# A change to a kernel

A Trainium2 kernel in raw Bass for eight cores. Each change is traced through the code before it is run; then its result is given, and at the end why.

## The inputs

From the reference program:

~~~python
D_MODEL = 1024
BATCH = 8
SEQ = 2048
DEPTH = 2
GRID_W = 64
CTX_LEN = 256
NORM_EPS = 1e-6
ROPE_BASE = 10000.0
RW_HEADS = 6
RW_HEAD_DIM = 64
RW_WIDTH = RW_HEADS * RW_HEAD_DIM
RW_DECAY_LORA = 64
RW_ICLR_LORA = 64
RW_GATE_LORA = 128
RW_GN_EPS = 64e-5
RW_IN = 3 * RW_WIDTH + 2 * RW_DECAY_LORA + 2 * RW_ICLR_LORA + RW_GATE_LORA
RW_SPLITS = (RW_WIDTH, 2 * RW_WIDTH, 3 * RW_WIDTH, 3 * RW_WIDTH + 2 * RW_DECAY_LORA,
             3 * RW_WIDTH + 2 * RW_DECAY_LORA + 2 * RW_ICLR_LORA)
HY_WIDTH = 256
HY_ORDER = 2
HY_SHORT_K = 3
HY_EMB_DIM = 33
HY_FILTER_HIDDEN = 64
HY_DECAY_TARGET = 1e-2
HY_FAST_DECAY = 0.3
HY_SLOW_DECAY = 1.5
HY_IN = (HY_ORDER + 1) * HY_WIDTH
NA_HEADS = 6
NA_HEAD_DIM = 64
NA_WIDTH = NA_HEADS * NA_HEAD_DIM
NA_WIN_ROWS = 8
NA_WIN_COLS = 16
NA_IN = 3 * NA_WIDTH
N_BRANCH = 3
GATE_IN = N_BRANCH * D_MODEL
P_IN = RW_IN + HY_IN + NA_IN + GATE_IN
IN_SPLITS = (RW_IN, RW_IN + HY_IN, RW_IN + HY_IN + NA_IN)
FF_DENSE = 2816
N_EXPERTS = 8
~~~

The reference program's inputs, by name, type and shape, before any split over the cores:

~~~text
x: float32 [8, 2048, 1024]
c: float32 [8, 1024]
ctx: float32 [8, 256, 1024]
c_ctx: float32 [1024]
ada_w: float32 [2, 1024, 6144]
ada_b: float32 [2, 6144]
norm1_g: float32 [2, 1024]
norm2_g: float32 [2, 1024]
w_in: float32 [2, 1024, 6528]
rw_shift: float32 [2, 2, 1536]
rw_w0: float32 [2, 2, 384]
rw_w2: float32 [2, 2, 64, 384]
rw_a0: float32 [2, 2, 384]
rw_a2: float32 [2, 2, 64, 384]
rw_g2: float32 [2, 128, 384]
rw_kk: float32 [2, 384]
rw_ka: float32 [2, 384]
rw_rk: float32 [2, 6, 64]
rw_gn_g: float32 [2, 384]
rw_gn_b: float32 [2, 384]
hy_conv_w: float32 [2, 3, 768]
hy_conv_b: float32 [2, 768]
hy_f_w1: float32 [2, 33, 64]
hy_f_b1: float32 [2, 64]
hy_f_w2: float32 [2, 64, 64]
hy_f_b2: float32 [2, 64]
hy_f_w3: float32 [2, 64, 1024]
hy_f_freq: float32 [2, 64]
hy_skip: float32 [2, 2, 256]
na_q_gain: float32 [2, 64]
na_k_gain: float32 [2, 64]
na_rpb: float32 [2, 6, 15, 31]
w_br_rw: float32 [2, 384, 1024]
w_br_hy: float32 [2, 256, 1024]
w_br_na: float32 [2, 384, 1024]
w_out: float32 [2, 1024, 1024]
ff_w1: float32 [1, 1024, 2816]
ff_w3: float32 [1, 1024, 2816]
ff_w2: float32 [1, 2816, 1024]
moe_router: float32 [1, 1024, 8]
moe_w1: float32 [1, 8, 1024, 3584]
moe_w3: float32 [1, 8, 1024, 3584]
moe_w2: float32 [1, 8, 3584, 1024]
~~~

## The kernel

This version passes the check below. Parts that the changes do not touch are left out, as marked.

~~~python
import math
from contextlib import ExitStack
import numpy as np
import ml_dtypes
import concourse.bass as bass
import concourse.mybir as mybir
from concourse.bass_utils import run_bass_kernel_spmd
F32 = mybir.dt.float32
BF16 = mybir.dt.bfloat16
I32 = mybir.dt.int32
ALU = mybir.AluOpType
AF = mybir.ActivationFunctionType
AX = mybir.AxisListType
D = 1024
SEQ = 2048
LC = 256
T = LC + SEQ
NT = T // 128
DEPTH = 2
GRID_W = 64
RW_W = 384
RW_IN = 1536
HY_W = 256
HY_IN = 768
NA_W = 384
NA_IN = 1152
P_IN = 6528
TOKC = P_IN - RW_IN
FF_DENSE = 2816
FF_EXPERT = 3584
NE = 8
NFB = FF_EXPERT // 512
# ... lines 33 to 40 stand in the diff
UROWS = T + 4
def urow(t):
    return 1 + t if t < LC else 3 + t
class Dep:
    __slots__ = ("w", "r")
    def __init__(self):
        self.w = None
        self.r = {}
class Locks:
    def __init__(self, items):
        self.free = list(items)
    def take(self):
        while not self.free:
            yield
        return self.free.pop(0)
    def give(self, x):
        self.free.append(x)
class Emitter:
    EPOCH = 24000
    def __init__(self, nc):
        self.nc = nc
        self.engs = {"pe": nc.tensor, "act": nc.scalar, "dve": nc.vector, "pool": nc.gpsimd, "sp": nc.sync}
        self.sems = {}
        self.epoch = {}
        self.cnt = {}
        for e in ("pe", "act", "dve", "pool"):
            self.epoch[e] = 0
            self.cnt[e] = 0
            self.sems[(e, 0)] = nc.alloc_semaphore(f"s_{e}_0")
# ... lines 70 to 103 left out
    def op(self, e, fn, reads=(), writes=()):
# ... lines 105 to 121 left out
    def group(self, fns, reads=(), writes=()):
# ... lines 123 to 142 left out
    def dma(self, q, out, in_, reads=(), writes=(), **kw):
        self._wait(q, self._collect(q, reads, writes))
        slot = self.dslot[q]
        self.dslot[q] += 1
        n = len(self.dsems[q])
        key = self.dsems[q][slot % n]
        use = slot // n
        if use > 0:
            self._wait(q, [(key, 16 * use)])
        ins = self.engs[q].dma_start(out=out, in_=in_, **kw)
        ins.then_inc(self.sems[key], 16)
        ev = (key, 16 * (use + 1))
        self.dlast[key] = ev[1]
        for d in reads:
            d.r[key] = ev[1]
        for d in writes:
            d.w = ev
            d.r = {}
        self.n_ins += 1
        return ins
    def idma(self, out, oi, in_, ii, reads=(), writes=()):
# ... lines 164 to 172 left out
        off = lambda a: None if a is None else bass.IndirectOffsetOnAxis(ap=a, axis=0)
        ins = self.engs[q].indirect_dma_start(out, off(oi), in_, off(ii))
# ... lines 175 to 209 left out
def host_constants():
# ... lines 211 to 255 left out
    for blk in range(4):
        for i in range(16):
            Pm[blk * 32 + i, blk * 32 + 16 + i] = -1.0
            Pm[blk * 32 + 16 + i, blk * 32 + i] = 1.0
# ... lines 260 to 285 left out
    c["mo_wi"] = np.ascontiguousarray(np.tile((np.arange(128)[:, None, None] + 128 * np.arange(NFB)[None, None, :]).astype(np.float32), (1, NSLOT, 1)))
    c["mo_j"] = np.ascontiguousarray(np.tile(np.arange(NSLOT, dtype=np.float32)[None, :], (128, 1)))
# ... lines 288 to 298 left out
def row_bc(ap_row, nparts=128):
    return bass.AP(ap_row.tensor, ap_row.offset, [[0, nparts]] + [list(x) for x in ap_row.ap[1:]])
class Builder:
    def __init__(self, layers=(0, 1), taps=(), inject=()):
        self.nc = nc = bass.Bass("TRN2", target_bir_lowering=False)
        self.em = Emitter(nc)
# ... lines 305 to 310 left out
        self.psall = nc.alloc_psum_tensor("psall", [128, 4096], F32)
# ... lines 312 to 315 left out
    def inp(self, name, shape, dtype=F32):
        a = self.nc.dram_tensor(name, list(shape), dtype, kind="ExternalInput").ap()
        self.I[name] = a
        return a
    def out(self, name, shape, dtype=F32):
        a = self.nc.dram_tensor(name, list(shape), dtype, kind="ExternalOutput").ap()
        self.outs[name] = a
        return a
    def scratch(self, name, shape, dtype=F32):
        return self.nc.dram_tensor(name, list(shape), dtype).ap()
    def sb(self, st, name, shape, dtype=F32):
        self.uid += 1
        return st.enter_context(self.nc.sbuf_tensor(f"{name}_{self.uid}", list(shape), dtype))
# ... lines 329 to 332 left out
    def load_const(self, st, name, dtype=F32, q="sp"):
        a = self.I[name]
        t = self.sb(st, name, list(a.shape), dtype)
# ... lines 336 to 338 left out
    def load_bc(self, st, name, row_ap, n, nparts=128):
# ... lines 340 to 343 left out
    def declare(self):
# ... lines 345 to 362 left out
        self.inp("moe_router", [1, D, NE])
        self.inp("moe_w1", [1, NE, D, FF_EXPERT]); self.inp("moe_w3", [1, NE, D, FF_EXPERT])
        self.inp("moe_w2", [1, NE, FF_EXPERT, D])
        hc = host_constants()
        for k, v in hc.items():
            self.inp(k, list(v.shape), BF16 if v.dtype == ml_dtypes.bfloat16 else F32)
# ... lines 369 to 372 left out
        self.xres = self.scratch("xres", [T, D])
# ... lines 374 to 378 left out
        self.w13c = self.scratch("w13c", [NE, NFB, 128, 2, 8, 512], BF16)
        self.w2c = self.scratch("w2c", [NE, NFB, 128, 4, D], BF16)
        self.hsort = self.scratch("hsort", [NROW, D], BF16)
        self.ysort = self.scratch("ysort", [NROW, D])
# ... lines 383 to 389 left out
    def tap(self, name, src_ap, shape, reads=()):
        if name in self.taps:
            o = self.out("tap_" + name, shape)
            self.em.dma("sp", o, src_ap, reads=list(reads))
    def res_rows(self, t):
        if self.xres_valid:
            return self.xres[t * 128:(t + 1) * 128, :]
# ... lines 397 to 401 left out
        st = self.gst
# ... lines 403 to 407 left out
        em = self.em
# ... lines 409 to 437 left out
        em = self.em
# ... lines 439 to 448 left out
        for S_, dS, _, _ in AB.values():
            self.em.op("dve", lambda e, S_=S_: e.scalar_tensor_tensor(S_[:], S_[:], 1.0, G, ALU.add, ALU.mult), reads=[dS, self.d_modv] + dG, writes=[dS])
    def rms_steps(self, X, dX, hm, dhm, hb, dhb, s0, s1, ds, A_, dA):
        em = self.em
# ... lines 453 to 458 left out
        em = self.em
# ... lines 460 to 466 left out
        em.group([lambda e, k=k: e.transpose(pb[:, k * 128:(k + 1) * 128], hb[:, k * 128:(k + 1) * 128], self.ident_b[:]) for k in range(8)],
                 reads=[dhb, self.d_ident_b], writes=[dp])
# ... lines 469 to 472 left out
    def stepper(self, makers, depth):
        state = {"active": [], "i": 0, "done": 0}
        def advance(n):
            while state["done"] < min(n, len(makers)):
                if len(state["active"]) < depth and state["i"] < len(makers):
                    state["active"].append(makers[state["i"]]()); state["i"] += 1
                for g in list(state["active"]):
# ... lines 480 to 488 left out
    def head(self, li):
        em = self.em
        with ExitStack() as st:
            P = self.dense_bufs(st)
            blks, load = self.proj_blocks(li, P)
            NX, N = 8, 4
            xt = [self.sb(st, f"xt{i}", [128, D]) for i in range(NX)]; dxt = [Dep() for _ in range(NX)]
            g = self.sb(st, "gn", [128, D]); dg = Dep()
            def ldx(t):
                em.dma("sp", xt[t % NX][:], self.res_rows(t), writes=[dxt[t % NX]])
            for t in range(NX):
                ldx(t)
# ... lines 501 to 510 left out
            def gen(t):
                b, x = t % N, t % NX
                yield from self.norm_steps(t, xt[x][:], dxt[x], hm[b][:], dhm[b], hb[b][:], dhb[b], ss[:, 2 * t:2 * t + 1], ss[:, 2 * t + 1:2 * t + 2], dss[t], AB[1 if t < 2 else 0], P["hT"], P["dhT"][t], psf)
                if t + NX < NT:
                    ldx(t + NX)
# ... lines 516 to 527 left out
    def proj_in(self, li, P, og, dog, ensure, blks, load):
        em = self.em
# ... lines 530 to 533 left out
        for bi, (c0, cn, kind) in enumerate(blks):
# ... lines 535 to 558 left out
            else:
                for t in range(NT):
# ... lines 561 to 566 left out
                    elif oi % 2:
# ... lines 568 to 574 left out
    def merge(self, li, last, st, post, singles, pairs, pre=None):
        em = self.em
        tiles = list(range(2, NT)) if last else list(range(NT))
# ... lines 578 to 596 left out
        psf, prf, inb = Locks(singles), Locks(pairs), Locks([0, 1, 2])
        def tile_gen(i, t):
# ... lines 599 to 602 left out
            m, dm, xt, dxt, mb, dmb = m_[b4], dm_[b4], xt_[b4], dxt_[b4], mb_[b4], dmb_[b4]
# ... lines 604 to 610 left out
            em.dma("act", xt[:], self.res_rows(t), reads=[self.dx[t]], writes=[dxt])
# ... lines 612 to 620 left out
            for br, (k0, k1) in enumerate(((0, 3), (3, 5), (5, 8))):
                pk = yield from prf.take()
                pr, dpr = self.psall[:, pk * 512:pk * 512 + 1024], [self.psd[pk], self.psd[pk + 1]]
                em.group([lambda e, k=k, nb=nb, pr=pr, k0=k0, k1=k1: e.matmul(pr[:, nb * 512:(nb + 1) * 512], ycT[:, k, :], wbr[:, k, nb * 512:(nb + 1) * 512], start=(k == k0), stop=(k == k1 - 1)) for nb in range(2) for k in range(k0, k1)],
                         reads=[dycT, dwbr[br]], writes=dpr)
                em.op("dve", lambda e, pr=pr, br=br: e.tensor_tensor(g[:, br, :], pr, g[:, br, :], ALU.mult), reads=dpr + [dg[br]], writes=[dg[br]])
                prf.give(pk)
# ... lines 628 to 642 left out
            pk = yield from prf.take()
            pr, dpr = self.psall[:, pk * 512:pk * 512 + 1024], [self.psd[pk], self.psd[pk + 1]]
            em.group([lambda e, k=k, nb=nb: e.matmul(pr[:, nb * 512:(nb + 1) * 512], mT[:, k, :], wo[:, k, nb * 512:(nb + 1) * 512], start=(k == 0), stop=(k == 7)) for nb in range(2) for k in range(8)],
                     reads=[dmT, dwo], writes=dpr)
            em.op("dve", lambda e: e.tensor_tensor(m[:], pr, Gt[:], ALU.mult), reads=dpr + [dG, self.d_modv], writes=[dm])
            prf.give(pk)
            em.op("dve", lambda e: e.tensor_tensor(xt[:], m[:], xt[:], ALU.add), reads=[dm, dxt], writes=[dxt])
            yield
            yield from post(i, t, xt[:], dxt, m[:], dm, mb[:], dmb, psf)
            em.dma("sp", self.xres[r0:r0 + 128, :], xt[:], reads=[dxt], writes=[self.dx[t]])
# ... lines 653 to 655 left out
    def mid(self, li):
        em = self.em
        FF, FB = FF_DENSE, 256
        nblk = FF // FB
        with ExitStack() as st:
# ... lines 661 to 668 left out
                em.dma("pool", W[b][:, 0, :, :], w1v[:, :, fb * FB:(fb + 1) * FB], writes=[P["dwx"][b]])
                em.dma("pool", W[b][:, 1, :, :], w3v[:, :, fb * FB:(fb + 1) * FB], writes=[P["dwx"][b]])
            with ExitStack() as s1:
                AB = self.load_ab(s1, li, 2, True)
                ss = self.sb(s1, "ss", [128, 2 * NT]); dss = [Dep() for _ in range(NT)]
                self.scale_ab(AB, li, 2, hT[:, 0, 0:2 * D].bitcast(F32), dhT)
                def post(i, t, X, dX, m, dm, mb, dmb, psf):
                    yield from self.norm_steps(t, X, dX, m, dm, mb, dmb, ss[:, 2 * t:2 * t + 1], ss[:, 2 * t + 1:2 * t + 2], dss[t], AB[1 if t < 2 else 0], hT, dhT[t], psf)
                def pre():
                    load13(0); load13(1)
                self.merge(li, False, s1, post, [0, 1], [2, 4, 6], pre)
            with ExitStack() as s2:
                og = [self.sb(s2, f"og{i}", [128, 512]) for i in range(8)]; dog = [Dep() for _ in range(8)]
                acc = self.sb(s2, "acc", [128, NT, D]); dacc = [Dep() for _ in range(NT)]
                w2b = [self.sb(s2, f"w2b{i}", [128, 2, D], BF16) for i in range(2)]; dw2 = [Dep(), Dep()]
                gT = self.sb(s2, "gT", [128, 2, T], BF16)
                tokblocks = [(s, min(512, T - s)) for s in range(0, T, 512)]
                dgT = [Dep() for _ in tokblocks]
                xt = [self.sb(s2, f"fxt{i}", [128, D]) for i in range(3)]; dxt = [Dep() for _ in range(3)]
                hb = [self.sb(s2, f"fhb{i}", [128, D], BF16) for i in range(3)]; dhb = [Dep() for _ in range(3)]
                ss = self.sb(s2, "fss", [128, 2 * NT]); dss = [Dep() for _ in range(NT)]
                G2 = {w: self.load_bc(s2, "G2", self.mod_row(li, w, 5), D) for w in (0, 1)}
                AB = self.load_ab(s2, li + 1, 1, True)
                self.scale_ab(AB, li + 1, 1, xt[2][:], [dxt[2]])
                P["wi"] = nblk
                blks, pload = self.proj_blocks(li + 1, P)
                def load2(fb):
                    em.dma("pool", w2b[fb % 2][:], w2v[:, fb * 2:(fb + 1) * 2, :], writes=[dw2[fb % 2]])
                si = 0
# ... lines 698 to 705 stand in the diff
                    for s, n in tokblocks[ib:ib + 1]:
                        rd = [P["dwx"][b]] + dhT[s // 128:(s + n) // 128]
                        for fc in range(2):
                            p1, dp1 = self.psum(); p3, dp3 = self.psum()
                            for a, (pp, dpp) in enumerate(((p1, dp1), (p3, dp3))):
                                em.group([lambda e, k=k, pp=pp, a=a: e.matmul(pp[:, 0:n], W[b][:, a, k, fc * 128:(fc + 1) * 128], hT[:, k, s:s + n], start=(k == 0), stop=(k == 7)) for k in range(8)], reads=rd, writes=[dpp])
                            sb_ = og[si % 4]; dsb = dog[si % 4]; si += 1
                            em.op("act", lambda e: e.activation(sb_[:, 0:n], p1[:, 0:n], AF.Silu), reads=[dp1], writes=[dsb])
                            em.op("dve", lambda e: e.tensor_tensor(gT[:, fc, s:s + n], p3[:, 0:n], sb_[:, 0:n], ALU.mult), reads=[dp3, dsb], writes=[dgT[ib]])
                def down(fb, t):
                    b = fb % 2
                    for nb in range(2):
                        ps, dp = self.psum()
                        em.group([lambda e, fc=fc: e.matmul(ps[:], gT[:, fc, t * 128:(t + 1) * 128], w2b[b][:, fc, nb * 512:(nb + 1) * 512], start=(fc == 0), stop=(fc == 1)) for fc in range(2)], reads=[dgT[t // 4], dw2[b]], writes=[dp])
                        asl = acc[:, t, nb * 512:(nb + 1) * 512]
                        if fb == 0:
                            em.op("dve", lambda e: e.tensor_copy(asl, ps[:]), reads=[dp], writes=[dacc[t]])
                        else:
                            em.op("dve", lambda e: e.tensor_tensor(asl, ps[:], asl, ALU.add), reads=[dp, dacc[t]], writes=[dacc[t]])
                for fb in range(nblk):
                    if 1 <= fb < nblk - 1:
                        load13(fb + 1)
                    if fb == nblk - 1:
                        pload(0)
                    if fb + 1 < nblk:
                        load2(fb + 1)
                    if fb < nblk - 1:
                        for ib in range(len(tokblocks)):
# ... lines 734 to 736 left out
                def tail(t):
                    x, dx_ = xt[t % 3], dxt[t % 3]
                    a = acc[:, t, :]; da = dacc[t]
                    w = 1 if t < 2 else 0
                    em.dma("sp", x[:], self.xres[t * 128:(t + 1) * 128, :], reads=[self.dx[t]], writes=[dx_])
# ... lines 742 to 749 left out
                    em.dma("sp", self.xres[t * 128:(t + 1) * 128, :], x[:], reads=[dx_], writes=[self.dx[t]])
# ... lines 751 to 754 left out
    def run_gens(self, makers, depth):
        active = []
        i = 0
        while i < len(makers) or active:
            if len(active) < depth and i < len(makers):
                active.append(makers[i]()); i += 1
            for g in list(active):
# ... lines 762 to 765 left out
    def precast_plan(self, li):
        plan = []
        W1, W3, W2 = self.I["moe_w1"][li // 2], self.I["moe_w3"][li // 2], self.I["moe_w2"][li // 2]
        for e_ in range(NE):
# ... lines 770 to 778 left out
        for _ in range(n):
# ... lines 780 to 784 left out
    def moe(self, li):
        em = self.em
        I = self.I
        NTL = SEQ // 128
        MAGIC_BIG = 1e30
        with ExitStack() as st:
            pos_i = self.sb(st, "pos_i", [128, NTL, 2], I32); dpos = Dep()
            wts = self.sb(st, "wts", [128, NTL, 2]); dwts = Dep()
            widx = self.sb(st, "widx", [128, NSLOT, NFB], I32); dwidx = Dep()
            G2, dG2 = self.load_bc(st, "G2", self.mod_row(li, 0, 5), D)
            with ExitStack() as st2:
                hbs = self.sb(st2, "hbs", [128, NTL, D], BF16); dhbs = [Dep() for _ in range(NTL)]
                G, dG = self.load_bc(st2, "G", I["norm2_g"][li:li + 1, :], D)
                S_, dS = self.load_bc(st2, "S", self.mod_row(li, 0, 4), D)
                B_, dB = self.load_bc(st2, "Bm", self.mod_row(li, 0, 3), D)
                em.op("dve", lambda e: e.scalar_tensor_tensor(S_[:], S_[:], 1.0, G[:], ALU.add, ALU.mult), reads=[dS, dG, self.d_modv], writes=[dS])
                Rt = self.sb(st2, "Rt", [128, 8, NE]); dRt = Dep()
                em.dma("sp", Rt[:], I["moe_router"][li // 2].rearrange("(k p) e -> p k e", p=128), writes=[dRt])
                lts, dlts = self.load_const(st2, "mo_ltri", BF16)
                onesb, dones = self.load_const(st2, "mo_ones", BF16)
                jv, djv = self.load_const(st2, "mo_j")
                hmT = [self.sb(st2, f"hmT{i}", [128, 8, 128]) for i in range(2)]; dhmT = [Dep(), Dep()]
                ss = self.sb(st2, "ss", [128, 2 * NTL]); dss = [Dep() for _ in range(NTL)]
                lps, dlps = self.ps[7], self.psd[7]
                def post(i, tt, X, dX, m, dm, mb, dmb, psf):
# ... lines 810 to 824 left out
                    em.group([lambda e, k=k: e.matmul(lps[:, t * NE:(t + 1) * NE], hmT[b][:, k, :], Rt[:, k, :], start=(k == 0), stop=(k == 7)) for k in range(8)],
# ... lines 826 to 831 left out
                shp = [128, NTL, NE]
                lg = self.sb(st2, "lg", shp); eq = [self.sb(st2, f"eq{i}", shp) for i in range(2)]; l2 = self.sb(st2, "l2", shp); ex = self.sb(st2, "ex", shp)
                selb = self.sb(st2, "selb", shp, BF16); rank = self.sb(st2, "rank", shp); sec = self.sb(st2, "sec", shp)
                rio = self.sb(st2, "rio", [128, 1, NE])
                m = [self.sb(st2, f"mx{i}", [128, NTL, 1]) for i in range(2)]
                w_ = [self.sb(st2, f"w_{i}", [128, NTL, 1]) for i in range(2)]
                posf = self.sb(st2, "posf", [128, NTL, 2]); ne = self.sb(st2, "ne", [128, 1, NE]); th = self.sb(st2, "th", [128, 9, NE]); ab = self.sb(st2, "ab", [128, 2, NE]); ends = self.sb(st2, "ends", [128, 2, NE])
                off = self.sb(st2, "off", [128, 4, NE]); ejf = self.sb(st2, "ejf", [128, NSLOT]); ejb = self.sb(st2, "ejb", [128, 2, NSLOT]); tj = self.sb(st2, "tj", [128, NSLOT, NE])
                dd = Dep()
                V = lambda fn, r=(): em.op("dve", fn, reads=[dd] + list(r), writes=[dd])
                bc = lambda a: a[:].to_broadcast(shp)
                V(lambda e: e.tensor_copy(lg[:].rearrange("p t e -> p (t e)"), lps[:, 0:NTL * NE]), [dlps])
                src = lg
                for i in range(2):
                    V(lambda e, i=i, src=src: e.reduce_max(m[i][:, :, 0], src[:], AX.X))
                    V(lambda e, i=i, src=src: e.tensor_tensor(eq[i][:], src[:], bc(m[i]), ALU.is_equal))
                    if i == 0:
                        V(lambda e: e.tensor_scalar(rio[:, 0, :], jv[:, 0:NE], -1.0, 16.0, ALU.mult, ALU.add), [djv])
                    V(lambda e, i=i: e.tensor_tensor(ex[:], eq[i][:], rio[:].to_broadcast(shp), ALU.mult))
                    V(lambda e: e.reduce_max(w_[0][:, :, 0], ex[:], AX.X))
                    V(lambda e, i=i: e.tensor_tensor(eq[i][:], ex[:], bc(w_[0]), ALU.is_equal))
                    if i == 0:
                        V(lambda e: e.scalar_tensor_tensor(l2[:], eq[0][:], -MAGIC_BIG, lg[:], ALU.mult, ALU.add))
                        src = l2
                V(lambda e: e.tensor_tensor(w_[1][:], m[1][:], m[0][:], ALU.subtract))
                em.op("act", lambda e: e.activation(w_[1][:], w_[1][:], AF.Exp), reads=[dd], writes=[dd])
                V(lambda e: e.tensor_tensor(selb[:], eq[0][:], eq[1][:], ALU.add))
                ps, dp = self.psum()
                sv = selb[:].rearrange("p t e -> p (t e)")
                W_ = NTL * NE
                fns = [lambda e: e.matmul(ps[:, 0:W_], lts[:], sv, start=True, stop=False)]
                for k in range(1, NTL):
                    fns.append(lambda e, k=k: e.matmul(ps[:, k * NE:W_], onesb[:], sv[:, 0:W_ - k * NE], start=False, stop=(k == NTL - 1)))
                for k in range(NTL):
                    fns.append(lambda e, k=k: e.matmul(ps[:, W_:W_ + NE], onesb[:], sv[:, k * NE:(k + 1) * NE], start=(k == 0), stop=(k == NTL - 1)))
                em.group(fns, reads=[dd, dlts, dones], writes=[dp])
                V(lambda e: e.tensor_copy(ne[:, 0, :], ps[:, W_:W_ + NE]), [dp])
                V(lambda e: e.tensor_copy(rank[:].rearrange("p t e -> p (t e)"), ps[:, 0:W_]), [dp])
                for k in range(8):
                    V(lambda e, k=k: e.tensor_scalar(th[:, k, :], ne[:, 0, :], MH * k + 0.5, None, ALU.is_gt))
                the = th[:].rearrange("p k e -> p e k")
                V(lambda e: e.reduce_sum(ab[:, 1, :], the[:, :, 0:8], AX.X))
                V(lambda e: e.reduce_sum(ab[:, 0, :], the[:, :, 1:8:2], AX.X))
                V(lambda e: e.scalar_tensor_tensor(ab[:, 1, :], ab[:, 0, :], -2.0, ab[:, 1, :], ALU.mult, ALU.add))
                V(lambda e: e.tensor_copy(ends[:, :, 0:1], ab[:, :, 0:1]))
# ... lines 877 to 883 stand in the diff
                V(lambda e: e.tensor_tensor(off[:, 3, :], off[:, 3, :], off[:, 1, :], ALU.mult))
                V(lambda e: e.tensor_tensor(off[:, 2, :], off[:, 2, :], off[:, 3, :], ALU.add))
                V(lambda e: e.tensor_scalar(off[:, 0, :], off[:, 0, :], float(MS), None, ALU.mult))
                V(lambda e: e.tensor_scalar(off[:, 3, :], ab[:, 0, :], float(MS), None, ALU.mult))
                V(lambda e: e.tensor_tensor(off[:, 2, :], off[:, 2, :], off[:, 0, :], ALU.subtract))
                V(lambda e: e.tensor_tensor(off[:, 2, :], off[:, 2, :], off[:, 3, :], ALU.subtract))
                V(lambda e: e.tensor_tensor(sec[:], rank[:], off[:, 3:4, :].to_broadcast(shp), ALU.is_ge))
                V(lambda e: e.tensor_tensor(sec[:], sec[:], off[:, 2:3, :].to_broadcast(shp), ALU.mult))
                V(lambda e: e.tensor_tensor(rank[:], rank[:], off[:, 0:1, :].to_broadcast(shp), ALU.add))
                V(lambda e: e.tensor_tensor(rank[:], rank[:], sec[:], ALU.add))
                for i in range(2):
                    V(lambda e, i=i: e.tensor_tensor(ex[:], eq[i][:], rank[:], ALU.mult))
                    V(lambda e, i=i: e.reduce_sum(posf[:, :, i], ex[:], AX.X))
                em.op("dve", lambda e: e.tensor_copy(pos_i[:], posf[:]), reads=[dd], writes=[dpos])
                for t in range(NTL):
                    for i in range(2):
                        em.idma(self.hsort, pos_i[:, t, i:i + 1], hbs[:, t, :], None, reads=[dpos, dhbs[t], self.d_hzero], writes=[Dep()])
                j3 = jv[:].rearrange("p (j o) -> p j o", o=1).to_broadcast([128, NSLOT, NE])
                for q in range(2):
                    V(lambda e, q=q: e.tensor_tensor(tj[:], j3, ends[:, q:q + 1, :].to_broadcast([128, NSLOT, NE]), ALU.is_ge), [djv])
                    V(lambda e, q=q: e.reduce_sum(ejb[:, q, :], tj[:], AX.X))
                eb = ejb[:, 1, :]
                rev = bass.AP(eb.tensor, eb.offset + NSLOT - 1, [list(eb.ap[0]), [-1, NSA]])
                V(lambda e: e.tensor_tensor(ejf[:, 0:NSA], rev, ejb[:, 0, 0:NSA], ALU.subtract))
# ... lines 908 to 914 stand in the diff
                em.op("dve", lambda e: e.tensor_copy(widx[:], wif[:]), reads=[dwif], writes=[dwidx])
                V(lambda e: e.tensor_scalar(w_[0][:], w_[1][:], 1.0, None, ALU.add))
                V(lambda e: e.reciprocal(w_[0][:], w_[0][:]))
                em.op("dve", lambda e: e.tensor_copy(wts[:, :, 0:1], w_[0][:]), reads=[dd], writes=[dwts])
                em.op("dve", lambda e: e.tensor_tensor(wts[:, :, 1:2], w_[0][:], w_[1][:], ALU.mult), reads=[dd], writes=[dwts])
# ... lines 920 to 925 stand in the diff
            NW = 3
            w13b = [self.sb(s4, f"w13b{i}", [128, 2, 8, 512], BF16) for i in range(NW)]
            w2b = [self.sb(s4, f"w2b{i}", [128, 4, D], BF16) for i in range(NW)]
            dw13 = [Dep() for _ in range(NW)]; dw2 = [Dep() for _ in range(NW)]
            gT = [self.sb(s4, f"mgT{i}", [128, 4, MS], BF16) for i in range(2)]; dgT = [Dep(), Dep()]
            sil = [self.sb(s4, f"sil{i}", [128, MS]) for i in range(2)]; dsil = [Dep(), Dep()]
            acc = [self.sb(s4, f"macc{i}", [128, 4, D]) for i in range(2)]; dacc = [[Dep() for _ in range(8)] for _ in range(2)]
            dys = Dep(); ys = []
            w13v = self.w13c.rearrange("e f p a k n -> (e f p) (a k n)")
            w2v = self.w2c.rearrange("e f p c n -> (e f p) (c n)")
            order = []
            ia = ib = 0
            for q in range(NSLOT):
                if ib < NSB and (q + 1) * NSB >= (ib + 1) * (NSLOT - 1) and q:
                    order.append((NSA + ib, NSA * MS + ib * MH, MH)); ib += 1
                else:
                    order.append((ia, ia * MS, MS)); ia += 1
            assert ia == NSA and ib == NSB
            def load_w(blk):
                j, fb = divmod(blk, NFB)
                b = blk % NW
                ix = widx[:, order[j][0], fb:fb + 1]
                em.idma(w13b[b][:].rearrange("p a k n -> p (a k n)"), None, w13v, ix, reads=[dwidx], writes=[dw13[b]])
                em.idma(w2b[b][:].rearrange("p c n -> p (c n)"), None, w2v, ix, reads=[dwidx], writes=[dw2[b]])
            def load_rows(j):
                _, r0, n = order[j]
                em.dma("act", rows[j % 2][:, 0:n // 128, :], self.hsort[r0:r0 + n, :].rearrange("(a p) f -> p a f", p=128), reads=[], writes=[drow[j % 2]])
            def prep(j):
                b = j % 2
# ... lines 955 to 964 left out
            NBLK = NSLOT * NFB
            load_rows(0)
            for i in range(NW - 1):
# ... lines 968 to 971 left out
            def up(blk):
                nonlocal si
                j, fb = divmod(blk, NFB)
                b = blk % NW
                n = order[j][2]
                for fc in range(4):
# ... lines 978 to 983 left out
                    em.op("dve", lambda e, sb_=sb_, p3=p3, fc=fc: e.tensor_tensor(gT[blk % 2][:, fc, 0:n], p3[:, 0:n], sb_[:, 0:n], ALU.mult), reads=[dp3, dsb], writes=[dgT[blk % 2]])
            def down(blk):
                j, fb = divmod(blk, NFB)
                b = blk % NW
                A = acc[j % 2]
                _, r0, n = order[j]
                for a in range(n // 128):
                    for nb in range(2):
                        ps, dp = self.psum()
                        em.group([lambda e, fc=fc, ps=ps, a=a, nb=nb: e.matmul(ps[:], gT[blk % 2][:, fc, a * 128:(a + 1) * 128], w2b[b][:, fc, nb * 512:(nb + 1) * 512], start=(fc == 0), stop=(fc == 3)) for fc in range(4)],
                                 reads=[dgT[blk % 2], dw2[b]], writes=[dp])
                        asl = A[:, a, nb * 512:(nb + 1) * 512]
                        da = dacc[j % 2][a * 2 + nb]
                        if fb == 0:
                            em.op("act", lambda e, ps=ps, asl=asl: e.activation(asl, ps[:], AF.Copy), reads=[dp], writes=[da])
                        else:
                            em.op("dve", lambda e, ps=ps, asl=asl: e.tensor_tensor(asl, ps[:], asl, ALU.add), reads=[dp, da], writes=[da])
                    if fb == NFB - 1:
                        das = dacc[j % 2][a * 2:a * 2 + 2]
                        em.op("dve", lambda e, a=a: e.tensor_tensor(A[:, a, :], A[:, a, :], G2[:], ALU.mult), reads=das + [dG2], writes=das)
                        d_ = Dep(); ys.append(d_)
                        em.dma("act", self.ysort[r0 + a * 128:r0 + (a + 1) * 128, :], A[:, a, :], reads=das, writes=[d_])
            for blk in range(NBLK):
                j, fb = divmod(blk, NFB)
                up(blk)
                if fb == 3 and j + 1 < NSLOT:
                    prep(j + 1)
                    if j + 2 < NSLOT:
                        load_rows(j + 2)
                if blk > 0:
# ... lines 1014 to 1038 stand in the diff
        C_Q = HY_IN
        NEG = -30000.0
        with ExitStack() as st:
            qT = self.sb(st, "qT", [128, 3, T], BF16); kT = self.sb(st, "kT", [128, 3, T], BF16)
            dq = [Dep() for _ in range(NT)]; dk = [Dep() for _ in range(NT)]
            V = self.sb(st, "V", [128, NT, NA_W], BF16); dV = [Dep() for _ in range(NT)]
            gI = self.sb(st, "naI", [128, 6, 832]); gE = self.sb(st, "naE", [128, 6, 14, 64]); dgI = Dep(); dgE = Dep()
            mk = self.sb(st, "namk", [128, 64]); dmk = Dep()
            zz = self.sb(st, "nazz", [128, 256]); dzz = Dep()
            G = self.I["na_G"][li]
            iv = gI[:, :, 0:576].rearrange("p h (a c) -> p h a c", a=9)
            dctx = Dep(); dhalf = Dep()
            em.op("dve", lambda e: e.memset(gI[:, :, 576:832], 0.0), writes=[dctx])
            em.op("dve", lambda e: e.memset(zz[:], 0.0), writes=[dzz])
            em.op("dve", lambda e: e.memset(iv[0:64, :, 8, :], NEG), writes=[dhalf])
            em.op("dve", lambda e: e.memset(iv[64:128, :, 0, :], NEG), writes=[dhalf])
            for j in range(2):
                pj = slice(64 * j, 64 * j + 64)
                em.dma("act", mk[pj, :], self.I["na_mask"], writes=[dmk])
                em.dma("act", gE[pj, :, :, :], G[:, :, 1 - j:15 - j, :], writes=[dgE])
                em.dma("act", iv[pj, :, j:j + 8, :], G[:, :, 3:11, :], writes=[dgI])
            mkb = lambda n: mk[:].rearrange("p (a c) -> p a c", a=1).to_broadcast([128, n, 64])
            def bias_steps():
                for h in range(6):
                    em.op("pool", lambda e, h=h: e.tensor_tensor(iv[:, h, :, :], iv[:, h, :, :], mkb(9), ALU.add), reads=[dgI, dmk, dhalf], writes=[dgI])
                    em.op("pool", lambda e, h=h: e.tensor_tensor(gE[:, h, :, :], gE[:, h, :, :], mkb(14), ALU.add), reads=[dgE, dmk], writes=[dgE])
                    yield
            gain = self.sb(st, "nagain", [128, 2, 64]); dgain = Dep()
            for j in range(2):
# ... lines 1068 to 1112 left out
            def prep_b(t):
# ... lines 1114 to 1117 left out
                em.op("dve", lambda e: e.tensor_tensor(j12(qkr[q][:]), j12(qkr[q][:]), ssm[:, t, :].rearrange("p (j o) -> p j o", o=1).to_broadcast([128, 12, 64]), ALU.mult), reads=[dqkr[q], dssm[t]], writes=[dqkr[q]])
                yield
                for qk in range(2):
                    em.op("pool", lambda e, qk=qk: e.tensor_tensor(j12(qkb[b][:])[:, qk * 6:qk * 6 + 6, :], j12(qkr[q][:])[:, qk * 6:qk * 6 + 6, :], gain[:, qk:qk + 1, :].to_broadcast([128, 6, 64]), ALU.mult),
# ... lines 1122 to 1145 left out
            def unit(u, g, h, qt, r0, a0, row0):
                need = [0, 1] if r0 is None else [0, 1, qt] + list(range(2 + r0 // 2, 2 + r0 // 2 + (5 if a0 is None else 4)))
# ... lines 1148 to 1181 left out
                elif a0 is None:
# ... lines 1183 to 1210 left out
                if h == 5:
# ... lines 1212 to 1214 left out
                    em.op("dve", lambda e: e.tensor_tensor(orow[gg][:], O[:, 0:384].rearrange("p (h v) -> p h v", h=6), sm[gg][:].to_broadcast([128, 6, 64]), ALU.mult), reads=[dO, dsm[gg]], writes=[dorow[gg]])
# ... lines 1216 to 1243 left out
    def hyena_seq(self, li, n, tag, tok0):
        em = self.em
# ... lines 1246 to 1250 left out
        with ExitStack() as st:
# ... lines 1252 to 1260 left out
            with ExitStack() as st2:
                w1 = self.sb(st2, "hyw1", [33, 64]); w2 = self.sb(st2, "hyw2", [64, 64]); w3 = self.sb(st2, "hyw3", [64, 1024]); dw = Dep()
                zT = self.sb(st2, "hyzT", [33, n]); dz = Dep()
                em.dma("sp", zT[:], I["hyz_" + tag], writes=[dz])
                em.dma("sp", w1[:], I["hy_f_w1"][li], writes=[dw]); em.dma("sp", w2[:], I["hy_f_w2"][li], writes=[dw]); em.dma("sp", w3[:], I["hy_f_w3"][li], writes=[dw])
                cols = self.sb(st2, "hycols", [64, 8]); dc = Dep()
                for j, nm in enumerate(("hy_f_freq", "hy_f_b1", "hy_f_b2")):
                    em.dma("sp", cols[:, j:j + 1], I[nm][li:li + 1, :].rearrange("o n -> n o"), writes=[dc], allow_slow_non_contiguous=True)
                dec = self.sb(st2, "hydec", [128, npc, 256]); ddec = Dep()
                em.dma("sp", dec[:], I["hydec_" + tag], writes=[ddec])
                ones, dones = self.load_const(st2, "ones_f")
# ... lines 1272 to 1274 left out
                h1T = self.sb(st2, "h1T", [64, n]); h2T = self.sb(st2, "h2T", [64, n])
                dh1 = [Dep() for _ in range(nb_)]; dh2 = [Dep() for _ in range(nb_)]
                NA_ = 3
                arg = [self.sb(st2, f"hyarg{i}", [64, 512]) for i in range(NA_)]; t1 = [self.sb(st2, f"hyt1{i}", [64, 512]) for i in range(NA_)]
                darg = [Dep() for _ in range(NA_)]; dt1 = [Dep() for _ in range(NA_)]
                ai = [0]
                def mlp(i):
                    s = i * 512
                    m = min(512, n - s)
                    for (wm, kk_, src, dsrc, dst, ddst, bcol) in ((w1, 33, zT, dz, h1T, dh1[i], 3), (w2, 64, h1T, dh1[i], h2T, dh2[i], 4)):
# ... lines 1285 to 1290 left out
                        em.op("dve", lambda e: e.tensor_scalar(T_[:, 0:m], A_[:, 0:m], PI, -2 * PI, ALU.is_gt, ALU.mult), reads=[dA], writes=[dT_])
# ... lines 1292 to 1299 left out
                he = self.sb(st2, "hye", [128, npc, 512], BF16); ho = self.sb(st2, "hyo", [128, npc, 512], BF16); dhe = [Dep() for _ in range(npc)]
                NF = 3
                hF = [self.sb(st2, f"hF{i}", [128, 1024]) for i in range(NF)]; dhF = [Dep() for _ in range(NF)]
                ab = [self.sb(st2, f"hyabs{i}", [128, 1024]) for i in range(NF)]; dab = [Dep() for _ in range(NF)]
                self.ps_n = 6
                pl = [(self.ps[6], self.psd[6]), (self.ps[7], self.psd[7])]
                def filt(pc):
                    b = pc % NF
                    pss = [self.psum(), self.psum()]
                    for blk in range(2):
                        ps, dp = pss[blk]
                        em.op("pe", lambda e, ps=ps, blk=blk: e.matmul(ps[:], h2T[:, pc * 128:(pc + 1) * 128], w3[:, blk * 512:(blk + 1) * 512], start=True, stop=True), reads=[dh2[pc * 128 // 512], dw], writes=[dp])
                    yield
                    for blk in range(2):
                        ps, dp = pss[blk]
                        em.op("dve", lambda e, ps=ps, blk=blk: e.tensor_tensor(hF[b][:, blk * 512:(blk + 1) * 512].rearrange("p (a c) -> p a c", a=2), ps[:].rearrange("p (a c) -> p a c", a=2),
                                                                             dec[:, pc:pc + 1, :].to_broadcast([128, 2, 256]), ALU.mult), reads=[dp, ddec], writes=[dhF[b]])
# ... lines 1317 to 1324 left out
                    em.op("dve", lambda e: e.tensor_tensor(o3(ho[:, pc, :]), hv[:, :, 0, :], hv[:, :, 1, :], ALU.subtract), reads=[dhF[b]], writes=[dhe[pc]])
                    yield
                    for blk in range(2):
                        em.op("pe", lambda e, blk=blk: e.matmul(pl[blk][0][:], ones[:], ab[b][:, blk * 512:(blk + 1) * 512], start=(pc == 0), stop=(pc == npc - 1)), reads=[dab[b], dones], writes=[pl[blk][1]])
                    yield
                tb = [[self.sb(st2, f"tb{i}{j}", [128, npc, 128], BF16) for j in range(2)] for i in range(2)]
# ... lines 1331 to 1342 left out
                ta = [self.sb(st2, f"hyta{i}", [128, 2, 512]) for i in range(2)]; dta = [Dep(), Dep()]
                self.ps_n = 8
                for fc in range(nc_):
# ... lines 1346 to 1352 left out
                    for j in range(2):
# ... lines 1354 to 1356 left out
                        for img, op in ((0, ALU.add), (1, ALU.subtract)):
# ... lines 1358 to 1362 left out
            zb = self.sb(st, "hyzb", [128, npc, HY_W], BF16); dzb = [Dep() for _ in range(npc)]
            xg = [self.sb(st, f"hyxg{i}", [128, npc, HY_W]) for i in range(2)]; dxg = [Dep(), Dep()]
            yT = self.sb(st, "hyyT", [128, 2, n], BF16); dyT = Dep()
            with ExitStack() as st3:
                raw = [self.sb(st3, f"hyraw{i}", [128, n]) for i in range(2)]; draw = [Dep(), Dep()]
                cT = [self.sb(st3, f"hycT{i}", [128, 2, nq]) for i in range(2)]; dcT = [Dep(), Dep()]
                def strm(ct):
# ... lines 1370 to 1375 left out
                    ev = lambda a, k: R[:, a:a + 2 * k - 1:2] if False else bass.AP(R[:].tensor, R[:].offset + a, [list(R[:].ap[0]), [2, k]])
                    od = lambda a, k: bass.AP(R[:].tensor, R[:].offset + a, [list(R[:].ap[0]), [-2, k]])
# ... lines 1378 to 1385 left out
                    for t0 in range(0, npc, 4):
# ... lines 1387 to 1396 left out
                        if s == 0:
                            em.op("pool", lambda e, t0=t0, k=k: e.tensor_copy(zb[:, t0:t0 + k, hf * 128:(hf + 1) * 128], z[:, t0:t0 + k, hf * 128:(hf + 1) * 128]), reads=dd, writes=dzb[t0:t0 + k])
# ... lines 1399 to 1412 left out
            def fwd(o, fc):
# ... lines 1414 to 1416 left out
                for (tab, ps, dp) in ((Ct, pP, dP), (St, pQ, dQ)):
                    em.group([lambda e, tab=tab, ps=ps, c=c: e.matmul(ps[:].rearrange("p (a c) -> p a c", a=2), tab[:, c, fc * 128:(fc + 1) * 128], zz2(zb, c), start=(c == 0), stop=(c == nc_ - 1)) for c in range(nc_)],
                             reads=[dT] + dzb, writes=[dp])
# ... lines 1420 to 1425 left out
                D(T["Xm"][:], T["dXm"], pP[:], T["qs"][:], ALU.subtract, [dP, T["dqs"]])
# ... lines 1427 to 1432 left out
                D(T["Y0"][:, L], T["dY0"], T["a1"][:, L], T["a1"][:, R_], ALU.subtract, [T["da1"]])
                D(T["Y0"][:, R_], T["dY0"], T["a2"][:, L], T["a2"][:, R_], ALU.add, [T["da2"]])
                D(T["Yc"][:, L], T["dYc"], T["b1"][:, L], T["b1"][:, R_], ALU.add, [T["db1"]])
                D(T["Yc"][:, R_], T["dYc"], T["b2"][:, L], T["b2"][:, R_], ALU.subtract, [T["db2"]])
# ... lines 1437 to 1439 left out
                D(GB[:, fc, R_], dG[fc], T["Y0"][:, L], T["Yc"][:, L], ALU.subtract, rd)
                D(GA[:, fc, R_], dG[fc], T["Y0"][:, R_], T["Yc"][:, R_], ALU.subtract, rd)
                yield
            def inv(o, tc):
# ... lines 1444 to 1449 left out
                bc = lambda t_: t_[:, o:o + 1, :].to_broadcast([128, 2, 256])
# ... lines 1451 to 1455 left out
                if o == 0:
                    em.op("dve", lambda e: e.tensor_tensor(zt, pa2[b][:], zz2(xg[o], tc), ALU.mult), reads=[dpa2[b], dxg[o]], writes=dz2)
                    yield
                    em.op("act", lambda e: e.activation(zz2(zb, tc), zt, AF.Copy), reads=dz2, writes=[dzb[tc], dzb[nc_ + tc]])
# ... lines 1460 to 1477 left out
    def rwkv(self, li, last):
        em = self.em
# ... lines 1480 to 1484 left out
        with ExitStack() as st:
# ... lines 1486 to 1503 left out
            with ExitStack() as sw:
# ... lines 1505 to 1509 left out
                for i in range(3):
# ... lines 1511 to 1513 left out
                    if i < 2:
                        em.op("dve", lambda e, i=i, x=x, y=y: e.tensor_tensor(y[:], x[:], wp[i][:], ALU.subtract), reads=[dx_, dwp[i]], writes=[dy_])
# ... lines 1516 to 1527 left out
            with ExitStack() as sb_:
# ... lines 1529 to 1538 left out
                    em.dma("sp", rw[:], U[tile * 128:(tile + 1) * 128, :], reads=[self.d_urw], writes=[dr])
# ... lines 1540 to 1576 left out
                for hp in range(3):
                    for t0 in range(0, NT, 4):
                        nb = min(4, NT - t0)
                        ps, dp = self.psum()
                        em.group([lambda e, ps=ps, t=t, t0=t0, hp=hp, j=j: e.matmul(ps[64 * j:64 * j + 64, (t - t0) * 128:(t - t0 + 1) * 128], rn4[:, t, hp, j:j + 1].to_broadcast([128, 64]), self.ident_f[:], start=True, stop=True)
# ... lines 1582 to 1611 left out
            tiles_of = [list(range(NT)), [1, 0] + list(range(NT - 1, 1, -1))]
            HJ = [(hp, j) for hp in range(3) for j in range(2)]
            js = [slice(0, 64), slice(64, 128)]
            def F(d, ti):
# ... lines 1616 to 1620 left out
                off = 1 if d == 0 else 0
# ... lines 1622 to 1642 left out
                em.op("act", lambda e: e.activation(Ei[:, :, :, off:off + 64], PF[:, 0:384].rearrange("p (h c t) -> p h c t", h=3, c=2), AF.Exp, scale=-CD), reads=[dPF], writes=[dEi])
# ... lines 1644 to 1668 left out
                em.op("dve", lambda e: e.tensor_tensor(p4(o["AR"][b][:, :, :, 64:128]), hct(r_[:, :, tk]), Ei[:, :, :, off:off + 64], ALU.mult), reads=[dr_, dEi], writes=[o["dAR"][b]])
# ... lines 1670 to 1681 left out
            def indep(d, ci):
# ... lines 1683 to 1702 left out
                em.op("pool", lambda e: e.tensor_tensor(R[:], MB3[:, :, 0:64], id2[:].rearrange("p (a t) -> p a t", a=1).to_broadcast([128, 3, 64]), ALU.add), reads=[dIt, did2], writes=[dR])
# ... lines 1704 to 1731 left out
            def chain(d, ci):
# ... lines 1733 to 1766 left out
                gC = o["gC"][b][:, c, :, :].to_broadcast([128, 3, 64])
# ... lines 1768 to 1789 left out
            for s_ in range(-4, NCH + 1):
# ... lines 1791 to 1802 left out
                for _ in range(7):
                    for g in list(live):
# ... lines 1805 to 1824 left out
            bcv = lambda ap: ap.to_broadcast([128, G, 64])
            em.op("dve", lambda e: e.reduce_sum(st_[:, 0, :, 0], yf, AX.X), reads=[dya] + dy, writes=[dst_])
            em.op("dve", lambda e: e.tensor_scalar(st_[:, 0, :, 0], st_[:, 0, :, 0], 1.0 / 64, None, ALU.mult), reads=[dst_], writes=[dst_])
            em.op("dve", lambda e: e.tensor_tensor(yf, yf, bcv(st_[:, 0, :, :]), ALU.subtract), reads=[dst_, dya], writes=[dya])
# ... lines 1829 to 1837 left out
            for q, al in ((0, ALU.mult), (1, ALU.add)):
                em.op("dve", lambda e, q=q, al=al: e.tensor_tensor(y3, y3, gnb[:, q:q + 1, :, :].rearrange("p o h v -> p o (h v)").to_broadcast([128, NCH, 192]), al), reads=[dgn, dya], writes=[dya])
# ... lines 1840 to 1897 left out
def kernel(**inputs):
# ... lines 1899 to 1902 left out
    res = run_bass_kernel_spmd(nc, in_maps, core_ids=list(range(8)))
    return np.stack([np.asarray(res.results[b]["y"]) for b in range(8)], axis=0).astype(np.float32)
~~~

## The check

Each version is built for the chip and then run in the instruction-level simulator with its race detector on. The run must end, and the outputs must be finite and agree with the reference within bounds. A version can fail by a data race, a semaphore race, a deadlock, NaN or inf, wrong values, a read of memory that it has not written, or a refusal by the build. The simulator fills memory that was never written with NaN and refuses most reads of bytes that still belong to an earlier tile.

## Change 1, to the kernel above

~~~diff
--- before.py
+++ after.py
@@ -33,8 +33,8 @@
 MS = 512
 MH = MS // 2
 NUNIT = (2 * SEQ + NE * (MH - 1)) // MH
-NSA = NUNIT // 2
 NSLOT = (NUNIT + NE) // 2
+NSA = NUNIT - NSLOT
 NSB = NSLOT - NSA
 NROW = NSA * MS + NSB * MH
 EPS = 1e-6
@@ -698,8 +698,8 @@
                 load2(0)
                 zb = self.sb(s2, "zerob", [128, 1, D], BF16); dzb = Dep()
                 em.op("dve", lambda e: e.memset(zb[:], 0.0), writes=[dzb])
-                for j in range(NROW // MS):
-                    em.dma("act", self.hsort[j * MS:(j + 1) * MS, :].rearrange("(a p) f -> p a f", p=128), zb[:].to_broadcast([128, 4, D]), reads=[dzb], writes=[Dep()])
+                for j in range(-(-NROW // MS)):
+                    em.dma("act", self.hsort[j * MS:min((j + 1) * MS, NROW), :].rearrange("(a p) f -> p a f", p=128), zb[:].to_broadcast([128, min(MS, NROW - j * MS) // 128, D]), reads=[dzb], writes=[Dep()])
                 def up(fb, ib):
                     nonlocal si
                     b = fb % 2
@@ -877,7 +877,7 @@
                 for q in range(1, NE):
                     V(lambda e, q=q: e.tensor_tensor(ends[:, :, q:q + 1], ends[:, :, q - 1:q], ab[:, :, q:q + 1], ALU.add))
                 V(lambda e: e.tensor_tensor(off[:, 0:2, :], ends[:], ab[:], ALU.subtract))
-                V(lambda e: e.tensor_scalar(off[:, 2, :], off[:, 1, :], float(MH), float(NSA * MS), ALU.mult, ALU.add))
+                V(lambda e: e.tensor_scalar(off[:, 2, :], off[:, 1, :], -float(MH), float(NSA * MS + (NSB - 1) * MH), ALU.mult, ALU.add))
                 V(lambda e: e.tensor_scalar(off[:, 3, :], off[:, 1, :], -float(MS), float((NSLOT - 1) * MS), ALU.mult, ALU.add))
                 V(lambda e: e.tensor_tensor(off[:, 3, :], off[:, 3, :], off[:, 2, :], ALU.subtract))
                 V(lambda e: e.tensor_scalar(off[:, 1, :], off[:, 1, :], NSB - 0.5, None, ALU.is_gt))
@@ -908,7 +908,15 @@
                 V(lambda e: e.tensor_scalar(tj[:, 0:NSA, 0], ejb[:, 0, 0:NSA], NE - 0.5, None, ALU.is_gt))
                 V(lambda e: e.tensor_tensor(ejf[:, 0:NSA], ejf[:, 0:NSA], tj[:, 0:NSA, 0], ALU.mult))
                 V(lambda e: e.tensor_tensor(ejf[:, 0:NSA], ejf[:, 0:NSA], ejb[:, 0, 0:NSA], ALU.add))
-                V(lambda e: e.tensor_copy(ejf[:, NSA:NSLOT], ejb[:, 1, 0:NSB]))
+                NP2 = (NSB + 1) // 2
+                pr = self.sb(st2, "pr", [128, 3, NP2, 2])
+                V(lambda e: e.tensor_copy(pr[:, 0, :, :], ejb[:, 0, NSA:NSA + NP2].rearrange("p (j o) -> p j o", o=1).to_broadcast([128, NP2, 2])))
+                prf = lambda i: pr[:, i, :, :].rearrange("p j o -> p (j o)")[:, 0:NSB]
+                rev2 = bass.AP(eb.tensor, eb.offset + NSB - 1, [list(eb.ap[0]), [-1, NSB]])
+                V(lambda e: e.tensor_tensor(prf(1), rev2, prf(0), ALU.subtract))
+                V(lambda e: e.tensor_scalar(prf(2), prf(0), NE - 0.5, None, ALU.is_gt))
+                V(lambda e: e.tensor_tensor(prf(1), prf(1), prf(2), ALU.mult))
+                V(lambda e: e.tensor_tensor(ejf[:, NSA:NSLOT], prf(0), prf(1), ALU.add))
                 V(lambda e: e.tensor_scalar(ejf[:], ejf[:], float(NE - 1), None, ALU.min))
                 wif, dwif = self.load_const(st2, "mo_wi")
                 em.op("dve", lambda e: e.scalar_tensor_tensor(wif[:], ejf[:].rearrange("p (j o) -> p j o", o=1).to_broadcast([128, NSLOT, NFB]), float(NFB * 128), wif[:], ALU.mult, ALU.add), reads=[dd, dwif], writes=[dwif])
@@ -920,6 +928,10 @@
                 self.ps_n = 8
                 em.barrier()
             em._wait("pool", em.bg_events())
+            NX, NG = 12, 8
+            xt = [self.sb(st, f"fxt{i}", [128, D]) for i in range(NX)]; dxt = [Dep() for _ in range(NX)]
+            def ldx(t):
+                em.dma("sp", xt[t % NX][:], self.xres[(t + 2) * 128:(t + 3) * 128, :], writes=[dxt[t % NX]])
             s4 = ExitStack()
             rows = [self.sb(s4, f"mrow{i}", [128, 4, D], BF16) for i in range(2)]; drow = [Dep(), Dep()]
             hTs = [self.sb(s4, f"mhT{i}", [128, 8, MS], BF16) for i in range(2)]; dhTs = [Dep(), Dep()]
@@ -1014,25 +1026,22 @@
                     down(blk - 1)
                 if blk + NW - 1 < NBLK:
                     load_w(blk + NW - 1)
+                elif blk + NW - 1 == NBLK:
+                    for t in range(NX):
+                        ldx(t)
             down(NBLK - 1)
             em.barrier()
             s4.close()
-            NG = 8
-            xt = [self.sb(st, f"fxt{i}", [128, D]) for i in range(NG)]; dxt = [Dep() for _ in range(NG)]
             ga = [self.sb(st, f"mga{i}", [128, 2, D]) for i in range(NG)]; dga = [[Dep(), Dep()] for _ in range(NG)]
-            def ldx(t):
-                em.dma("sp", xt[t % NG][:], self.xres[(t + 2) * 128:(t + 3) * 128, :], writes=[dxt[t % NG]])
-            for t in range(NG):
-                ldx(t)
             for t in range(NTL):
-                b = g = t % NG
+                b, g = t % NX, t % NG
                 for i in range(2):
                     em.idma(ga[g][:, i, :], None, self.ysort, pos_i[:, t, i:i + 1], reads=[dpos], writes=[dga[g][i]])
                 em.op("dve", lambda e, g=g, b=b, t=t: e.scalar_tensor_tensor(xt[b][:], ga[g][:, 0, :], wts[:, t, 0:1], xt[b][:], ALU.mult, ALU.add), reads=[dga[g][0], dwts, dxt[b]], writes=[dxt[b]])
                 em.op("dve", lambda e, g=g, b=b, t=t: e.scalar_tensor_tensor(xt[b][:], ga[g][:, 1, :], wts[:, t, 1:2], xt[b][:], ALU.mult, ALU.add), reads=[dga[g][1], dwts, dxt[b]], writes=[dxt[b]])
                 em.dma("act", self.y[t * 128:(t + 1) * 128, :], xt[b][:], reads=[dxt[b]], writes=[Dep()])
-                if t + NG < NTL:
-                    ldx(t + NG)
+                if t + NX < NTL:
+                    ldx(t + NX)
             em.barrier()
     def na(self, li, last):
         em = self.em
~~~

### Trace

1. Hunks in order.
   - Constants: NSA and NSB change, and with them NROW, which sizes `hsort` and `ysort`.
   - `mid`: the zero fill of `hsort` gets a partial last DMA.
   - `off[:, 2, :]`: half sections get reversed row addresses.
   - Slot-to-expert table: a new tile `pr` and an AP `rev2` feed `ejf[:, NSA:NSLOT]`.
   - `moe`: the `xt` tiles on `st` become twelve and are allocated before `s4`.
   - Block loop: an `elif` issues twelve loads from `xres` on the SP queue.
   - Combine: indices become `t % NX` for `xt` and `t % NG` for `ga`.

2. Constants. NUNIT = (4096 + 8*255)//256 = 6136//256 = 23. NSLOT = 31//2 = 15, as before. NSA goes from 11 to 23-15 = 8 and NSB from 4 to 7. NROW goes from 6656 to 4096 + 1792 = 5888. NSLOT is unchanged, so `mo_wi`, `mo_j`, `widx`, `ejb` and `tj` keep their shapes.

3. Zero fill. ceil(5888/512) = 12 trips. j=0 covers rows 0 to 511, j=5 rows 2560 to 3071, and j=11 rows 5632 to 5887, with a source of [128, 2, D]. The destination view has a = 256/128 = 2, so the shapes agree. All rows are covered and none lies past the end. The line that sets `self.d_hzero` is not printed; the diff does not alter it.

4. Can eight full slots hold the work? For expert e, u counts the `th` entries. `ab[:, 0]` = floor(u/2) and `ab[:, 1]` = u mod 2. Let A and B be their sums. Each expert wastes at most 255 rows, so 2A + B <= 23. A can reach 11, above NSA = 8, so full sections numbered 8 to 10 must go elsewhere.
   Full section f has row f*512 through `off[:, 0]`. For f = 8 that is row 4096, the start of the half region; f = 10 spans 5120 to 5631. An overflowing full section therefore occupies two adjacent half slots.

5. Half sections. The new line gives row -256*h + 4096 + 6*256 = 5632 - 256*h. h=0 lands at 5632, h=3 at 4864, h=6 at 4096. For h >= 7 the `NSB - 0.5` mask selects (14-h)*512; h=7 gives 3584, full slot 7. `off[:, 1]` is overwritten by the mask only after both address lines have read it.
   Can the two fills collide? With A > 8, the pairs use 2(A-8) half slots, and 2(A-8) + B <= 23 - 16 = 7, so they fit. With B = 8, 2A <= 15 gives A <= 7, leaving slot 7 free. No overlap exists for any routing.

6. Does `pos` follow? For rank >= 512*full, the sum is rank + off0 + (off2 - off0 - 512*full), which is the half row plus the remainder. Otherwise it is rank + off0. The largest row is 5632 + 255 = 5887, inside NROW.

7. Expert table for full slots. `rev` reads index 14-j for j = 0..7, so j=7 reads half 7, matching row 3584. It is used only where `ejb[:, 0, j]` is 8.

8. Expert table for half slots. NP2 = 4; `ejb[:, 0, 8:12]` is inside 15 columns. The broadcast copy writes all 8 values of `pr[:, 0]`; `prf(0)` takes the first 7. Slot k gets full section 8 + k//2, matching step 4.
   `rev2` starts at 6 and steps -1 seven times, so k=0 reads h=6 and k=6 reads h=0, matching step 5. `prf(1)` and `prf(2)` are written over 7 columns before those columns are read; the eighth column is never read. If the full entry is 8, the sum is `rev2`; otherwise it is the full entry. The final `min` clamps unused slots to expert 7, whose rows are zero.
   Are the operands legal? All are fp32 SBUF tensors with partition start 0, so the Trainium skill's hang between inputs in different quadrants does not arise. Read-after-write on VectorE needs a semaphore by the skill; every new instruction goes through `V`, which reads and writes `dd`. The body of `op` is left out.

9. Processing order. The condition becomes (q+1)*7 >= (ib+1)*14. q=0 takes a full slot, q=1 a half, q=2 a full, q=13 the seventh half, q=14 the eighth full. The assertion `ia == NSA and ib == NSB` holds. Odd j use 256 rows, and `load_rows`, `up` and `down` all use n from `order`. `down` writes every `ysort` row of each slot: 8*512 + 7*256 = 5888. Lines 955 to 964 of `prep` are left out.

10. Space with `xt` live beside `s4`. `rows` 16384, `hTs` 16384, `w13b` 49152, `w2b` 24576, `gT` 8192, `sil` 4096, `acc` 32768: 151552 bytes. `xt` adds 12*4096 = 49152. `pos_i`, `wts`, `widx` and `G2` add 128 + 128 + 420 + 4096 = 4772. The sum is 205476 against about 212992 usable, leaving 7516 for the unprinted persistent tiles.
   Do those fit? In `mid`, `acc` 73728, `og` 16384, `w2b` 8192, `gT` 9216, `xt` 12288, `hb` 6144, `fss` 144, `G2` 8192 and `zerob` 2048 give 136336. Two pairs of `AB` rows would add 16384, `hT` 36864 and two W buffers 16384: 205968, beside the same persistent tiles. The `AB`, `hT` and W declarations are unprinted, so this is strong support, not proof. Later `ga` (65536) replaces `s4` and is smaller.

11. Early loads. NBLK = 105; the `elif` is true only at blk = 103. `ldx(0)` to `ldx(11)` read `xres` rows 256 to 1791. Could `xres` still be in flight? Its writers in `merge` come before the `em.barrier()` that closes `st2`, and the loads come after it. The same barrier separates old `st2` bytes from `xt`. The barrier's body is left out, but `s4` reuses the `st2` space behind it too, under SP and ACT DMAs. Apart from these loads into `xt`, no printed code in the block loop writes `xres` or `xt`.

12. Combine. t=0: b=0, g=0; the accumulate waits on `dxt[0]`, then `ldx(12)` writes `xt[0]` and must wait for the output store through `reads=[dxt[b]]`. t=3 issues `ldx(15)`, rows 2176 to 2303, the end of T. t=8: b=8, g=0; the gather waits through `dga[0]` for the accumulates of t=0. t=15: b=3, g=7 uses the row loaded by `ldx(15)`. The lambdas bind g, b and t.

13. Weighing. Addressing, the expert table and the order agree for every routing, and the loads are ordered. The riskiest new access is the early SP write into `xt`, closed by the barrier before `em._wait("pool", em.bg_events())` and by `dxt`. The main residue is the SBUF total, where a refusal would come first. The forecast is a pass.

Verdict before the run: it passes the check (chance of passing: 90 in 100).

### Result

The version passed the check. It also gave the right result on a Trainium2 chip.

## Why change 1 passed

A near version produced NaN or inf:

~~~text
NonfiniteError: hsort has 124928 nan elements, 47.65625%
~~~

From that version to this one:

~~~diff
--- before.py
+++ after.py
@@ -699,6 +699,6 @@
                 zb = self.sb(s2, "zerob", [128, 1, D], BF16); dzb = Dep()
                 em.op("dve", lambda e: e.memset(zb[:], 0.0), writes=[dzb])
-                for j in range(NROW // MS):
-                    em.dma("act", self.hsort[j * MS:(j + 1) * MS, :].rearrange("(a p) f -> p a f", p=128), zb[:].to_broadcast([128, 4, D]), reads=[dzb], writes=[Dep()])
+                for j in range(-(-NROW // MS)):
+                    em.dma("act", self.hsort[j * MS:min((j + 1) * MS, NROW), :].rearrange("(a p) f -> p a f", p=128), zb[:].to_broadcast([128, min(MS, NROW - j * MS) // 128, D]), reads=[dzb], writes=[Dep()])
                 def up(fb, ib):
                     nonlocal si
~~~

The place that could most easily have broken is the zero fill of `hsort`. The scatter writes only the routed rows, but `load_rows` reads whole slots, so the padding rows depend on the fill. Change 1 moves NROW from 6656, which is exactly 13 * 512, to 5888, which is 11.5 * 512. The kernel before was protected by that exact division alone.

The near version keeps `range(NROW // MS)`: 11 trips, rows 0 to 5631. Rows 5632 to 5887 are left unfilled. The new address line, `float(NSA * MS + (NSB - 1) * MH)` = 5632, puts the first half section exactly there.

Its message fits. 124928 elements are 122 rows of 1024, and 47.65625% is 122/256, so the refused access covers one 256-row slot in which 134 rows were scattered. The message names only `hsort`, but no other slot that `load_rows` reads holds unfilled rows, so that is the load of the slot at 5632.

`range(-(-NROW // MS))` gives a twelfth trip, and `min((j + 1) * MS, NROW)` stops it at 5888 with a two-block source. The deciding rule comes from the code and the check: every row read must first be written, and unwritten memory holds NaN.

The trace in hindsight. The forecast was right. Step 3 decided it: twelve trips, the last covering rows 5632 to 5887, recounted from 5888 and 512. Steps 4 to 9 give the matching address, expert and order maps, and their numbers recount. No step's conclusion is false here, but step 11 speaks of SP DMAs into `s4`, and the printed code shows only the ACT loads of `load_rows` and the `idma` gathers writing there. Steps 3, 8, 9, 10 and 11 leaned on left-out lines: where `self.d_hzero` is set, the body of `op`, part of `prep`, the persistent tiles and the barrier. The pass settles the space doubt of step 10 for the build. The right result on the chip bears out the orderings of steps 8, 11 and 12 for the runs made there, while a routing with more than eight full sections is not known to have been run.

To carry over. When a change alters the row count of a scratch buffer that is cleared in fixed-size chunks and later read in whole slots, divide the new count by the chunk and check that the remainder is cleared too.
